# A change to a kernel

A Trainium2 kernel in Tile for eight cores. Each change is traced through the code before it is run; then its result is given, and at the end why.

## The reference

~~~python
import jax, jax.numpy as jnp
from jax import lax
import numpy as np
D_MODEL = 2048
BATCH = 1
SEQ = 512
DEPTH = 1
CHUNK = 64
Q_BLOCK = 128
SB_HEADS = 8
SB_HEAD_DIM = 128
SB_WIDTH = SB_HEADS * SB_HEAD_DIM
SGU_GROUPS = 8
SGU_GROUP_DIM = 128
SGU_WIDTH = SGU_GROUPS * SGU_GROUP_DIM
SGU_LEN = 128
D_FF = 4 * D_MODEL
IN_COLS = 3 * SB_WIDTH + 2 * SGU_WIDTH + 2 * D_MODEL
EPS = 1e-6
kernel_name = "hybrid_stickbreak_sgu_block"
def rms_norm(x, g):
    xf = x.astype(jnp.float32)
    y = xf * lax.rsqrt(jnp.mean(xf * xf, axis=-1, keepdims=True) + EPS)
    return (y * g.astype(jnp.float32)).astype(x.dtype)
def layer_norm(x, g, b):
    xf = x.astype(jnp.float32)
    mu = jnp.mean(xf, axis=-1, keepdims=True)
    xc = xf - mu
    y = xc * lax.rsqrt(jnp.mean(xc * xc, axis=-1, keepdims=True) + EPS)
    return (y * g.astype(jnp.float32) + b.astype(jnp.float32)).astype(x.dtype)
def stick_breaking_attention(q, k, v):
    seq = q.shape[2]
    scale = SB_HEAD_DIM ** -0.5
    outs = []
    for blk in range(seq // Q_BLOCK):
        q0 = blk * Q_BLOCK
        kend = q0 + Q_BLOCK
        qb = q[:, :, q0:kend].astype(jnp.float32)
        kb = k[:, :, :kend].astype(jnp.float32)
        vb = v[:, :, :kend]
        z = jnp.einsum('bhtd,bhsd->bhts', qb, kb) * scale
        t_idx = q0 + jnp.arange(Q_BLOCK)[:, None]
        s_idx = jnp.arange(kend)[None, :]
        past = s_idx < t_idx
        log_keep = jnp.where(past, jax.nn.log_sigmoid(-z), 0.0)
        tail = lax.cumsum(log_keep, axis=3, reverse=True) - log_keep
        log_a = jax.nn.log_sigmoid(z) + tail
        a = jnp.where(past, jnp.exp(log_a), 0.0)
        outs.append(jnp.einsum('bhts,bhsd->bhtd', a.astype(v.dtype), vb))
    return jnp.concatenate(outs, axis=2)
def spatial_gating(u, v, ln_g, ln_b, w_s, b_s):
    bsz, seq, _ = v.shape
    v = layer_norm(v, ln_g, ln_b)
    vc = v.reshape(bsz, seq // SGU_LEN, SGU_LEN, SGU_GROUPS, SGU_GROUP_DIM)
    pos = jnp.arange(SGU_LEN)
    mask = (pos[None, :] // CHUNK) <= (pos[:, None] // CHUNK)
    w = jnp.where(mask[None], w_s, jnp.zeros_like(w_s))
    mixed = jnp.einsum('gij,bcjgd->bcigd', w, vc) + b_s.T[:, :, None]
    return u * mixed.reshape(bsz, seq, SGU_WIDTH)
def setup_float32(seed: int = 0) -> dict:
    key = jax.random.key(0)
    ks = jax.random.split(key, 16)
    f32 = jnp.float32
    nrm = lambda k, shape, s: jax.random.normal(k, shape, f32) * s
    return {
        "x": nrm(ks[0], (BATCH, SEQ, D_MODEL), 1.0),
        "g_mix": 1.0 + nrm(ks[1], (DEPTH, D_MODEL), 0.05),
        "w_in": nrm(ks[2], (DEPTH, D_MODEL, IN_COLS), D_MODEL ** -0.5),
        "g_q": 1.0 + nrm(ks[3], (DEPTH, SB_HEADS, SB_HEAD_DIM), 0.05),
        "g_k": 1.0 + nrm(ks[4], (DEPTH, SB_HEADS, SB_HEAD_DIM), 0.05),
        "sgu_ln_g": 1.0 + nrm(ks[5], (DEPTH, SGU_WIDTH), 0.05),
        "sgu_ln_b": nrm(ks[6], (DEPTH, SGU_WIDTH), 0.02),
        "w_spatial": nrm(ks[7], (DEPTH, SGU_GROUPS, SGU_LEN, SGU_LEN), SGU_LEN ** -0.5),
        "b_spatial": 1.0 + nrm(ks[8], (DEPTH, SGU_GROUPS, SGU_LEN), 0.05),
        "w_oa": nrm(ks[9], (DEPTH, SB_WIDTH, D_MODEL), SB_WIDTH ** -0.5),
        "w_ob": nrm(ks[10], (DEPTH, SGU_WIDTH, D_MODEL), SGU_WIDTH ** -0.5),
        "w_out": nrm(ks[11], (DEPTH, D_MODEL, D_MODEL), D_MODEL ** -0.5),
        "g_ff": 1.0 + nrm(ks[12], (DEPTH, D_MODEL), 0.05),
        "w_ff1": nrm(ks[13], (DEPTH, D_MODEL, D_FF), D_MODEL ** -0.5),
        "w_ff2": nrm(ks[14], (DEPTH, D_FF, D_MODEL), D_FF ** -0.5),
    }
def reference_float32(x, g_mix, w_in, g_q, g_k, sgu_ln_g, sgu_ln_b, w_spatial, b_spatial,
              w_oa, w_ob, w_out, g_ff, w_ff1, w_ff2):
    bsz, seq, _ = x.shape
    splits = [SB_WIDTH, 2 * SB_WIDTH, 3 * SB_WIDTH,
              3 * SB_WIDTH + SGU_WIDTH, 3 * SB_WIDTH + 2 * SGU_WIDTH,
              3 * SB_WIDTH + 2 * SGU_WIDTH + D_MODEL]
    for l in range(DEPTH):
        h = rms_norm(x, g_mix[l])
        proj = h @ w_in[l]
        q, k, v_sb, u, v_sg, gate_a, gate_b = jnp.split(proj, splits, axis=-1)
        q = rms_norm(q.reshape(bsz, seq, SB_HEADS, SB_HEAD_DIM), g_q[l])
        k = rms_norm(k.reshape(bsz, seq, SB_HEADS, SB_HEAD_DIM), g_k[l])
        v_sb = v_sb.reshape(bsz, seq, SB_HEADS, SB_HEAD_DIM)
        o = stick_breaking_attention(q.transpose(0, 2, 1, 3), k.transpose(0, 2, 1, 3),
                                     v_sb.transpose(0, 2, 1, 3))
        y_a = o.transpose(0, 2, 1, 3).reshape(bsz, seq, SB_WIDTH) @ w_oa[l]
        u = jax.nn.gelu(u, approximate=False)
        v_sg = jax.nn.gelu(v_sg, approximate=False)
        s = spatial_gating(u, v_sg, sgu_ln_g[l], sgu_ln_b[l], w_spatial[l], b_spatial[l])
        y_b = s @ w_ob[l]
        merged = jax.nn.sigmoid(gate_a) * y_a + jax.nn.sigmoid(gate_b) * y_b
        x = x + merged @ w_out[l]
        h2 = rms_norm(x, g_ff[l])
        x = x + jnp.square(jax.nn.relu(h2 @ w_ff1[l])) @ w_ff2[l]
    return x
_drawn_inputs = setup_float32
def setup_float32(seed=0):
    import zlib
    import numpy as np
    out = dict(_drawn_inputs(seed))
    spreads = {}
    factors = {'g_q': 7.947, 'g_k': 7.617, 'sgu_ln_g': 3.799, 'sgu_ln_b': 8.0, 'b_spatial': 3.626}
    for name, (base, spread) in spreads.items():
        noise = np.random.default_rng([zlib.crc32(name.encode()), seed]).standard_normal(out[name].shape)
        drawn = base * np.exp(spread * noise) if base else spread * noise
        out[name] = __import__('jax').numpy.asarray(drawn.astype(out[name].dtype))
    for name, factor in factors.items():
        out[name] = (out[name] * factor).astype(out[name].dtype)
    return out
def setup_inputs():
    return {k: jnp.asarray(v).astype(jnp.bfloat16) for k, v in setup_float32(0).items()}
def reference(**inputs):
    out = reference_float32(**{k: v.astype(jnp.float32) for k, v in inputs.items()})
    return jax.tree.map(lambda v: v.astype(jnp.bfloat16), out)
~~~

## The kernel

This version passes the check below.

~~~python
import concourse.bass as bass
from concourse import mybir
BF = mybir.dt.bfloat16
F32 = mybir.dt.float32
ALU = mybir.AluOpType
ACT = mybir.ActivationFunctionType
CORES = ("core_a", "core_b", "hbm")
GROUPS = [list(range(8))]
EPS = 1e-6
NEG = -30000.0
def input_shard_spec():
    return {
        "x": (None, None, CORES),
        "g_mix": (None, CORES),
        "g_q": (None, CORES, None),
        "g_k": (None, CORES, None),
        "sgu_ln_g": (None, CORES),
        "sgu_ln_b": (None, CORES),
        "w_spatial": (None, CORES, None, None),
        "b_spatial": (None, CORES, None),
        "w_oa": (None, None, CORES),
        "w_ob": (None, None, CORES),
        "w_out": (None, None, CORES),
        "g_ff": (None, CORES),
        "w_ff1": (None, None, CORES),
        "w_ff2": (None, None, CORES),
    }
def kernel(tc, ins, outs):
    nc = tc.nc
    PE, V, S, G, SP = nc.tensor, nc.vector, nc.scalar, nc.gpsimd, nc.sync
    out = outs[0]
    x = ins["x"]
    ET = mybir.EngineType
    DEP = mybir.DependencyInfo(mybir.DependencyClass.Sync, mybir.DependencyReason.DATA)
    with (
        tc.sbuf_pool(name="const", bufs=1) as cp,
        tc.sbuf_pool(name="acts", bufs=1) as ap_,
        tc.sbuf_pool(name="tmp", bufs=4) as tp,
        tc.psum_pool(name="mm", bufs=4) as mmp,
        tc.psum_pool(name="zz", bufs=2) as zzp,
        tc.psum_pool(name="sm", bufs=2) as smp,
        tc.manual_schedule(engines={ET.PE, ET.Activation, ET.DVE, ET.SP}),
    ):
        last = {}
        T = {}
        waiting = []
        def defer(n, fn):
            waiting.append([n, fn])
        def MM(*a, **k):
            last["pe"] = PE.matmul(*a, **k)
            for w in waiting:
                w[0] -= 1
            while waiting and waiting[0][0] <= 0:
                waiting.pop(0)[1]()
        def TR(*a):
            last["pe"] = PE.transpose(*a)
        def mm(dt=F32, shape=None):
            return mmp.tile(shape or [128, 512], dt, name="mm", tag="mm")
        def sm(shape, dt=F32):
            return smp.tile(shape, dt, name="sm", tag="sm")
        def A(i, shape, name):
            return ap_.tile(shape, BF, name=name, tag=f"A{i}")
        xo = ap_.tile([128, 4, 256], BF, name="xo")
        S.dma_start(out=xo[:], in_=x[0].rearrange("(t p) c -> p t c", p=128))
        pid = SP.partition_id()
        w_in = ins["w_in"]
        sp_loads = []
        def load_win(tile, c0, col, n):
            for kh in range(2):
                d = SP.dma_start(
                    out=tile[:, kh * 8:(kh + 1) * 8, c0:c0 + n],
                    in_=w_in[0, kh * 1024:(kh + 1) * 1024, bass.ds(pid * n + col, n)].rearrange("(k p) c -> p k c", p=128),
                )
                sp_loads.append(d)
        stag = cp.tile([128, 128], BF, name="stag")
        stag2 = cp.tile([128, 128], BF, name="stag2")
        zer = cp.tile([128, 512], BF, name="zer")
        V.memset(stag[:], 0.0)
        V.memset(zer[:], 0.0)
        S.dma_start(out=stag[0:2, :], in_=ins["g_mix"][0, :].rearrange("(k p) -> k p", p=128))
        S.preload_act_table_set("gelu_and_others")
        onesf = cp.tile([128, 128], F32, name="onesf")
        V.memset(onesf[:], 1.0)
        identf = cp.tile([128, 128], F32, name="identf")
        G.affine_select(out=identf[:], in_=onesf[:], compare_op=ALU.is_equal, fill=0.0, base=0, pattern=[[-1, 128]], channel_multiplier=1)
        ident = cp.tile([128, 128], BF, name="ident")
        V.tensor_copy(ident[:], identf[:])
        mhalf = cp.tile([128, 4], F32, name="mhalf")
        V.memset(mhalf[:], -0.5)
        V.memset(stag2[:], 0.0)
        w_ga = A(4, [128, 16, 256], "w_ga")
        w_vv = A(5, [128, 16, 256], "w_vv")
        w_qk = A(6, [128, 16, 256], "w_qk")
        w_gb = A(7, [128, 16, 256], "w_gb")
        w_u = ap_.tile([128, 16, 128], BF, name="w_u", tag="G0")
        load_win(w_ga, 0, 5120, 256)
        def load_rest(behind):
            first = len(sp_loads)
            load_win(w_qk, 0, 0, 128)
            load_win(w_qk, 128, 1024, 128)
            load_win(w_vv, 0, 2048, 128)
            load_win(w_vv, 128, 4096, 128)
            load_win(w_u, 0, 3072, 128)
            load_win(w_gb, 0, 7168, 256)
            tc.add_manual_dep(sp_loads[first].ins, behind.ins.name, DEP, reason="the x exchange goes first")
        wsp = cp.tile([128, 128], BF, name="wsp")
        rows = cp.tile([1, 1, 128], BF, name="rows")
        def load_small():
            G.dma_start(out=stag2[0:1, :], in_=ins["g_q"][0, :, :])
            G.dma_start(out=stag2[1:2, :], in_=ins["g_k"][0, :, :])
            G.dma_start(out=stag2[2:3, :], in_=ins["sgu_ln_g"][:, :])
            G.dma_start(out=stag2[3:5, :], in_=ins["g_ff"][0, :].rearrange("(k p) -> k p", p=128))
            G.dma_start(out=wsp[:], in_=ins["w_spatial"][0, 0, :, :])
            G.dma_start(out=stag2[5:6, :], in_=ins["sgu_ln_b"][:, :])
            G.dma_start(out=rows[:, 0, :], in_=ins["b_spatial"][0, :, :])
        w_ab = ap_.tile([128, 2, 8, 256], BF, name="w_ab", tag="w_ab")
        w_ob, w_oa = w_ab[:, 0], w_ab[:, 1]
        w1 = [ap_.tile([128, 16, 256], BF, name=f"w1_{i}") for i in range(4)]
        w2 = [ap_.tile([128, 8, 2, 256], BF, name="w2_0")]
        queue = []
        def later(dst, src):
            queue.append((dst, src))
        def halves(tile, src, n):
            r = src.rearrange("(k p) c -> p k c", p=128)
            for kh in range(2):
                later(tile[:, kh * n:(kh + 1) * n, :], r[:, kh * n:(kh + 1) * n, :])
        later(w_ob, ins["w_ob"][0].rearrange("(k p) c -> p k c", p=128))
        later(w_oa, ins["w_oa"][0].rearrange("(k p) c -> p k c", p=128))
        def later_wo():
            T["w_o"] = ap_.tile([128, 16, 256], BF, name="w_o", tag="w_o")
            r_ = ins["w_out"][0].rearrange("(k p) c -> p k c", p=128)
            for kh in (1, 0):
                queue.insert(2, (T["w_o"][:, kh * 8:(kh + 1) * 8, :], r_[:, kh * 8:(kh + 1) * 8, :]))
        for i in range(4):
            halves(w1[i], ins["w_ff1"][0, :, i * 256:(i + 1) * 256], 8)
        def later_w2(i):
            for j in range(2):
                later(w2[i][:, :, j, :], ins["w_ff2"][0].rearrange("(r f j p) c -> p f j r c", r=8, f=4, j=2, p=128)[:, i, j])
        def pace(n=1):
            for _ in range(n):
                if queue:
                    dst, src = queue.pop(0)
                    d = SP.dma_start(out=dst, in_=src)
                    tc.add_manual_dep(d.ins, last["pe"].ins.name, DEP, reason="pace the weight loads")
        pc = cp.tile([128, 2], F32, name="pc")
        pc2 = cp.tile([128, 8], F32, name="pc2")
        gq = cp.tile([128, 1], F32, name="gq")
        trif = cp.tile([128, 128], F32, name="trif")
        tri = cp.tile([128, 128], BF, name="tri")
        mneg = cp.tile([128, 128], BF, name="mneg")
        nones = cp.tile([128, 128], BF, name="nones")
        epsc = cp.tile([128, 1], F32, name="epsc")
        nident = cp.tile([128, 128], BF, name="nident")
        onesm = cp.tile([128, 128], BF, name="onesm")
        gk, lng, gff, nlnb = pc2[:, 1:2], pc2[:, 2:3], pc2[:, 3:5], pc2[:, 6:7]
        G.affine_select(out=trif[:], in_=onesf[:], compare_op=ALU.is_ge, fill=0.0, base=0, pattern=[[-1, 128]], channel_multiplier=1)
        def warmup(warm, n):
            for _ in range(n):
                PE.matmul(warm[:], zer[:, 0:128], zer[:], start=True, stop=True)
        def first_consts():
            ps = sm([128, 128], BF)
            TR(ps[:], stag[:], ident[:])
            V.tensor_copy(pc[:], ps[:, 0:2])
        def more_consts():
            V.tensor_scalar(tri[:], trif[:], -1.0, None, ALU.mult)
            V.tensor_scalar(mneg[:], trif[:], NEG, None, ALU.mult)
            V.memset(epsc[:], EPS)
            V.memset(onesm[:], 1.0 / 128.0)
        cur = {}
        def open_group(outs_, n):
            cur["cm"] = tc.collective(replica_groups=GROUPS, shared_outs=outs_, sems=n)
            cur["cc"] = cur["cm"].__enter__()
            cur["i"] = 0
        def close_group():
            cur["cm"].__exit__(None, None, None)
        def allgather(dst, src):
            cc, i = cur["cc"], cur["i"]
            cur["i"] += 1
            cc.remote_dma_broadcast_einops(dst, src, remote_sem=cc.sems[i], repeat="R p f -> S p R f")
            cc.wait_inc(cc.sems[i], 16, acquire=[dst])
        xT = [A(2, [128, 2, 8, 2, 128], "xT0"), A(3, [128, 8, 2, 2, 128], "xT1")]
        x_snd = ap_.tile([128, 4, 2, 128], BF, name="x_snd", tag="xsnd")
        ssq = cp.tile([128, 4], F32, name="ssq")
        ssq_all = cp.tile([128, 8, 4], F32, name="ssq_all")
        r = cp.tile([128, 4], F32, name="r")
        rT = cp.tile([128, 512], F32, name="rT")
        def xk(h, k):
            return xT[0][:, :, k // 2, k % 2, :] if h == 0 else xT[1][:, k // 2, :, k % 2, :]
        def xkt(tb, k):
            return xT[0][:, tb, k // 2, k % 2, :] if tb < 2 else xT[1][:, k // 2, tb - 2, k % 2, :]
        def prep(tb):
            pt = mm(BF, [128, 2, 128])
            for m in range(2):
                TR(pt[:, m, :], xo[:, tb, m * 128:(m + 1) * 128], ident[:])
            d = V.tensor_tensor(x_snd[:, tb], pt[:], pc[:].unsqueeze(2).to_broadcast([128, 2, 128]), ALU.mult)
            if tb < 2:
                allgather(xT[0][:, tb].rearrange("p r m t -> p r (m t)"), x_snd[:, tb].rearrange("p m t -> p (m t)"))
            elif tb == 3:
                allgather(xT[1][:].rearrange("p r b m t -> p r (b m t)"), x_snd[:, 2:4].rearrange("p b m t -> p (b m t)"))
            jk = tp.tile([128, 256], BF, name="jk0", tag="jk", bufs=2)
            S.activation(jk[:], xo[:, tb, :], ACT.Square, accum_out=ssq[:, tb:tb + 1])
            return d
        def stat():
            V.tensor_reduce(r[:], ssq_all[:].rearrange("p r t -> p t r"), mybir.AxisListType.X, ALU.add)
            V.tensor_scalar(r[:], r[:], 1.0 / 2048.0, EPS, ALU.mult, ALU.add)
            G.tensor_tensor(r[:], r[:], mhalf[:], ALU.pow)
        rd = [cp.tile([128, 2, 128], BF, name=f"rd{h}") for h in range(2)]
        def rdiag(h):
            for b in range(2):
                rc = r[:, 2 * h + b:2 * h + b + 1]
                V.tensor_scalar(rd[h][:, b], nident[:], rc, None, ALU.mult)
        def rbc(h):
            ps = sm([128, 256])
            MM(ps[:], nones[:], rd[h][:].rearrange("p a b -> p (a b)"), start=True, stop=True)
            V.tensor_copy(rT[:, hs(h)], ps[:])
        def hs(h):
            return slice(h * 256, h * 256 + 256)
        def rTb(h):
            return rT[:, hs(h)].unsqueeze(1).to_broadcast([128, 2, 256])
        def proj(ps, w, h, m):
            for k in range(16):
                MM(ps, w[:, k, m * 128:(m + 1) * 128], xk(h, k), start=(k == 0), stop=(k == 15))
        tga = ap_.tile([128, 2, 2, 256], F32, name="tga")
        tgb = ap_.tile([128, 2, 2, 256], F32, name="tgb")
        def gate_evac(ps, tg, h):
            V.tensor_tensor(tg[:, h], ps[:], rTb(h), ALU.mult)
        def gate_tanh(tg, h):
            S.activation(tg[:, h], tg[:, h], ACT.Tanh, scale=0.5)
        v_sb = ap_.tile([128, 4, 128], BF, name="v_sb")
        vg = ap_.tile([128, 4, 128], F32, name="vg")
        st = cp.tile([128, 4, 2], F32, name="st")
        def vv(tb):
            ps = mm(F32, [128, 256])
            for k in range(16):
                MM(ps[:], xkt(tb, k), w_vv[:, k, :], start=(k == 0), stop=(k == 15))
            S.mul(vg[:, tb, :], ps[:, 128:256], r[:, tb:tb + 1])
            V.tensor_scalar(v_sb[:, tb, :], ps[:, 0:128], r[:, tb:tb + 1], None, ALU.mult)
        def vgelu():
            for tb in range(4):
                S.activation(vg[:, tb, :], vg[:, tb, :], ACT.Gelu, accum_out=st[:, tb, 0:1])
                jk = tp.tile([128, 128], F32, name="jk", tag="jk", bufs=2)
                V.scalar_tensor_tensor(jk[:], vg[:, tb, :], 1.0, vg[:, tb, :], ALU.mult, ALU.mult, accum_out=st[:, tb, 1:2])
        st_all = cp.tile([128, 8, 8], F32, name="st_all")
        tot = cp.tile([128, 8], F32, name="tot")
        mom = cp.tile([128, 4], F32, name="mom")
        rstd = cp.tile([128, 4], F32, name="rstd")
        vn = ap_.tile([128, 4, 128], BF, name="vn")
        def ln_exchange():
            allgather(st_all[:], st[:].rearrange("p a b -> p (a b)"))
        def ln_stats():
            V.tensor_reduce(tot[:], st_all[:].rearrange("p r a -> p a r"), mybir.AxisListType.X, ALU.add)
            V.scalar_tensor_tensor(rstd[:], tot[:, 0:8:2], 1.0 / 1048576.0, tot[:, 0:8:2], ALU.mult, ALU.mult)
            V.scalar_tensor_tensor(rstd[:], tot[:, 1:8:2], 1.0 / 1024.0, rstd[:], ALU.mult, ALU.subtract)
            V.tensor_scalar(rstd[:], rstd[:], 0.0, EPS, ALU.max, ALU.add)
            G.tensor_tensor(rstd[:], rstd[:], mhalf[:], ALU.pow)
            V.tensor_scalar(mom[:], tot[:, 0:8:2], 1.0 / 1024.0, None, ALU.mult)
        def ln_apply():
            for tb in range(4):
                V.tensor_scalar(vn[:, tb, :], vg[:, tb, :], mom[:, tb:tb + 1], rstd[:, tb:tb + 1], ALU.subtract, ALU.mult)
        wT = cp.tile([128, 128], BF, name="wT")
        bias2 = cp.tile([128, 128], F32, name="bias2")
        def spatial_consts():
            ps = sm([128, 128], BF)
            TR(ps[:], stag2[:], ident[:])
            V.tensor_copy(pc2[:], ps[:, 0:8])
            V.tensor_scalar(gq[:], pc2[:, 0:1], 128.0 ** -0.5, None, ALU.mult)
            V.tensor_scalar(nlnb, pc2[:, 5:6], -1.0, None, ALU.mult)
        def spatial_consts1():
            ps = sm([128, 128], BF)
            TR(ps[:], wsp[:], ident[:])
            V.tensor_copy(wT[:], ps[:])
            V.memset(wT[64:128, 0:64], 0.0)
        nrow = cp.tile([128, 128], F32, name="nrow")
        def spatial_consts2():
            ps = sm([128, 2, 128])
            MM(ps[:, 0], nones[:], wT[:], start=True, stop=True)
            MM(ps[:, 1], nones[0:1, :], rows[:, 0, :], start=True, stop=True)
            V.tensor_scalar(nrow[:], ps[:, 1], -1.0, None, ALU.mult)
            V.scalar_tensor_tensor(bias2[:], ps[:, 0], nlnb, nrow[:], ALU.mult, ALU.add)
        qn = ap_.tile([128, 512], BF, name="qn")
        kn = ap_.tile([128, 512], BF, name="kn")
        qs = [None, None]
        sq = [None, None]
        facs = [None, None]
        def qk_evac(h, ps):
            qs[h] = tp.tile([128, 2, 256], F32, name="qs", tag="f2")
            V.tensor_tensor(qs[h][:], ps[:], rTb(h), ALU.mult)
            sq[h] = tp.tile([128, 512], BF, name="sq", tag="b1", bufs=6)
            S.activation(sq[h][:], qs[h][:].rearrange("p a b -> p (a b)"), ACT.Square)
        def qk_norm(h):
            ms = sm([128, 512])
            MM(ms[:], onesm[:], sq[h][:], start=True, stop=True)
            fac = facs[h] = tp.tile([128, 2, 256], F32, name="fac", tag="f2")
            facf = fac[:].rearrange("p a b -> p (a b)")
            S.activation(facf, ms[:], ACT.Ln, bias=epsc[:, 0:1])
            S.activation(facf, facf, ACT.Exp, scale=-0.5)
        def qk_scale(h):
            fac = facs[h]
            V.scalar_tensor_tensor(qn[:, hs(h)], qs[h][:, 0, :], gq[:, 0:1], fac[:, 0, :], ALU.mult, ALU.mult)
            V.scalar_tensor_tensor(kn[:, hs(h)], qs[h][:, 1, :], gk, fac[:, 1, :], ALU.mult, ALU.mult)
        ug = ap_.tile([128, 512], F32, name="ug")
        def uproj(h):
            ps = mm(F32, [128, 256])
            proj(ps[:], w_u, h, 0)
            V.tensor_tensor(ug[:, hs(h)], ps[:], rT[:, hs(h)], ALU.mult)
        def ugelu():
            S.activation(ug[:], ug[:], ACT.Gelu)
        o_snd = ap_.tile([128, 2, 256], BF, name="o_snd")
        s_snd = ap_.tile([128, 512], BF, name="s_snd")
        def sgu():
            ps = sm([128, 4, 128])
            for b in range(4):
                MM(ps[:, b, :], vn[:, b, :], wT[:], start=True, stop=True)
            t1 = tp.tile([128, 4, 128], F32, name="t1", tag="f2")
            V.scalar_tensor_tensor(t1[:], ps[:], lng, bias2[:].unsqueeze(1).to_broadcast([128, 4, 128]), ALU.mult, ALU.add)
            for h in range(2):
                V.tensor_tensor(s_snd[:, hs(h)], t1[:, 2 * h:2 * h + 2].rearrange("p a b -> p (a b)"), ug[:, hs(h)], ALU.mult)
            for h in range(2):
                allgather(T["s_all"][:, h], s_snd[:, hs(h)])
        class Att:
            def __init__(self, h):
                self.h, self.nb = h, 2 * h + 2
                self.width = [512] * h + [384]
                self.hi, self.at, self.z, self.m, self.sp = [], [], [], [], []
                self.cols = []
                for sb in range(self.nb):
                    t0 = 128 if sb == self.nb - 1 else 0
                    self.cols.append((sb // 2, (sb % 2) * 256, 256 - t0, t0))
            def scores(self, p):
                h = self.h
                if h == 0:
                    zt = mm()
                else:
                    zt = zzp.tile([128, 512], F32, name="zz", tag="zz")
                self.z.append(zt)
                for sb in (2 * p, 2 * p + 1):
                    _, c0, n, t0 = self.cols[sb]
                    first = sb % 2 == 0
                    diag = sb >= 2 * h
                    MM(zt[:, c0:c0 + n], kn[:, sb * 128:(sb + 1) * 128], qn[:, h * 256 + t0:h * 256 + 256], start=first, stop=not diag, skip_group_check=True)
                    if diag:
                        MM(zt[:, c0:c0 + 128], ident[:], mneg[:], start=False, stop=True, skip_group_check=True)
            def soft_a(self, p):
                w, z = self.width[p], self.z[p]
                m = tp.tile([128, 512], F32, name="att_m", tag="f2")
                V.tensor_scalar(m[:, 0:w], z[:, 0:w], 30.0, None, ALU.min)
                S.activation(m[:, 0:w], m[:, 0:w], ACT.Exp)
                S.activation(m[:, 0:w], m[:, 0:w], ACT.Ln, bias=1.0)
                self.m.append(m)
            def soft_b(self, p):
                w, z, m = self.width[p], self.z[p], self.m[p]
                sp = tp.tile([128, 512], F32, name="att_sp", tag="f2")
                V.tensor_tensor(sp[:, 0:w], m[:, 0:w], z[:, 0:w], ALU.max)
                a = tp.tile([128, 512], BF, name="att_hi", tag="b1", bufs=6)
                V.tensor_copy(a[:, 0:w], sp[:, 0:w])
                self.hi.append(a)
                self.sp.append(sp)
            def soft_c(self, p):
                w = self.width[p]
                V.tensor_tensor(self.m[p][:, 0:w], self.sp[p][:, 0:w], self.hi[p][:, 0:w], ALU.subtract)
            def tails(self):
                nb, cols = self.nb, self.cols
                for sb in range(nb - 1, -1, -1):
                    p, c0, n, t0 = cols[sb]
                    zt = self.z[p]
                    MM(zt[:, c0:c0 + n], tri[:], self.hi[p][:, c0:c0 + n], start=False, stop=sb == nb - 1, skip_group_check=True)
                    for s2 in range(sb + 1, nb):
                        p2, c2, n2, t2 = cols[s2]
                        d = t2 - t0
                        MM(zt[:, c0 + d:c0 + d + n2], nones[:], self.hi[p2][:, c2:c2 + n2], start=False, stop=s2 == nb - 1, skip_group_check=True)
                    if sb % 2 == 0:
                        w = self.width[p]
                        a = tp.tile([128, 512], BF, name="att_a", tag="at", bufs=2)
                        m = self.m[p]
                        V.tensor_tensor(m[:, 0:w], zt[:, 0:w], m[:, 0:w], ALU.subtract)
                        S.activation(a[:, 0:w], m[:, 0:w], ACT.Exp)
                        self.at.insert(0, a)
            def values(self):
                h = self.h
                po = sm([128, 256])
                for sb, (p, c0, n, t0) in enumerate(self.cols):
                    MM(po[:, t0:256], v_sb[:, sb, :], self.at[p][:, c0:c0 + n], start=(sb == 0), stop=(sb == self.nb - 1))
                V.tensor_copy(o_snd[:, h, :], po[:])
                allgather(T["o_all"][:, h], o_snd[:, h, :])
        m_snd = ap_.tile([128, 2, 2, 256], BF, name="m_snd")
        m_all = [None, None]
        def merge_a(h):
            pa = mm(F32, [128, 2, 256])
            for m in range(2):
                for k in range(8):
                    MM(pa[:, m, :], w_oa[:, k, m * 128:(m + 1) * 128], T["o_all"][:, h, k, :], start=(k == 0), stop=(k == 7))
            V.scalar_tensor_tensor(tga[:, h], tga[:, h], 1.0, pa[:], ALU.add, ALU.mult)
        def merge_b(h):
            for m in range(2):
                pb = mm(F32, [128, 256])
                for k in range(8):
                    MM(pb[:], w_ob[:, k, m * 128:(m + 1) * 128], T["s_all"][:, h, k, :], start=(k == 0), stop=(k == 7))
                tb_ = tp.tile([128, 256], F32, name="mb", tag="f1", bufs=2)
                V.scalar_tensor_tensor(tb_[:], tgb[:, h, m, :], 1.0, pb[:], ALU.add, ALU.mult)
                V.tensor_tensor(m_snd[:, h, m, :], tb_[:], tga[:, h, m, :], ALU.add)
                allgather(m_all[h][:, m], m_snd[:, h, m, :])
        xn = ap_.tile([128, 4, 256], BF, name="xn")
        g_all = [None, None]
        sx = cp.tile([128, 4], F32, name="sx")
        sx_all = cp.tile([128, 8, 4], F32, name="sx_all")
        rr2 = cp.tile([128, 4], F32, name="rr2")
        def wout(h):
            def send(b):
                tb = 2 * h + b
                pt = sm([128, 2, 128], BF)
                for m in range(2):
                    TR(pt[:, m, :], xn[:, tb, m * 128:(m + 1) * 128], ident[:])
                V.tensor_tensor(T["g_snd"][:, tb], pt[:], gff.unsqueeze(2).to_broadcast([128, 2, 128]), ALU.mult)
                allgather(g_all[h][:, b], T["g_snd"][:, tb].rearrange("p a b -> p (a b)"))
                if tb == 3:
                    allgather(sx_all[:], sx[:])
                    close_group()
            for b in range(2):
                tb = 2 * h + b
                ps = mm(F32, [128, 256])
                n = 0
                for m in range(2):
                    for rk in range(8):
                        MM(ps[:], m_all[h][:, m, rk, b * 128:(b + 1) * 128], T["w_o"][:, rk * 2 + m, :], start=(n == 0), stop=(n == 15))
                        n += 1
                V.scalar_tensor_tensor(xn[:, tb, :], ps[:], 0.5, xo[:, tb, :], ALU.mult, ALU.add)
                jk = tp.tile([128, 256], BF, name="jk2", tag="jk", bufs=2)
                S.activation(jk[:], xn[:, tb, :], ACT.Square, accum_out=sx[:, tb:tb + 1])
                defer(8, lambda b=b: send(b))
        def ff_scale():
            V.tensor_reduce(rr2[:], sx_all[:].rearrange("p r t -> p t r"), mybir.AxisListType.X, ALU.add)
            V.tensor_scalar(rr2[:], rr2[:], 1.0 / 2048.0, EPS, ALU.mult, ALU.add)
            V.reciprocal(rr2[:], rr2[:])
        act_tag = [[2, 3, 4, 5], [6, 7, 0, 1]]
        act_all = [None, None]
        def ff1(h):
            for fp in range(4):
                ps = mm(F32, [128, 2, 2, 128])
                for j in range(2):
                    for k in range(16):
                        MM(ps[:, j], w1[fp][:, k, j * 128:(j + 1) * 128],
                           g_all[h][:, :, k // 2, (k % 2) * 128:(k % 2) * 128 + 128], start=(k == 0), stop=(k == 15))
                if h == 0 and fp == 0:
                    for hh in range(2):
                        act_all[hh] = [A(act_tag[hh][f], [128, 8, 512], f"act{hh}{f}") for f in range(4)]
                    open_group([a[:] for hh in range(2) for a in act_all[hh]], 8)
                a = tp.tile([128, 512], BF, name="ft", tag="ft", bufs=3)
                pf = ps[:].rearrange("p a b c -> p (a b c)")
                rl = tp.tile([128, 512], F32, name="rl", tag="f2")
                S.activation(rl[:], pf, ACT.Relu)
                V.tensor_tensor(a[:], rl[:], pf, ALU.mult)
                allgather(act_all[h][fp][:], a[:])
                yield fp
        y_snd = ap_.tile([128, 4, 256], BF, name="y_snd")
        def ff2(tb):
            h, b = tb // 2, tb % 2
            if tb == 0:
                for hh in range(2):
                    full[hh] = ap_.tile([128, 2, 2048], BF, name=f"full{hh}", tag=("G0", "o_all")[hh])
                open_group([f[:] for f in full], 8)
            f = full[h][:, b, :].rearrange("p (r c) -> p r c", r=8)
            o = out[0, tb * 128:(tb + 1) * 128, :].rearrange("p (r c) -> p r c", r=8)
            for c0, c1 in (((0, 256),) if tb < 3 else ((0, 64), (64, 128), (128, 192), (192, 224), (224, 256))):
                ps = mm(F32, [128, c1 - c0])
                n = 0
                for fp in range(4):
                    for rk in range(8):
                        for j in range(2):
                            MM(ps[:], act_all[h][fp][:, rk, j * 256 + b * 128:j * 256 + b * 128 + 128], w2[fp][:, rk, j, c0:c1], start=(n == 0), stop=(n == 63))
                            n += 1
                V.scalar_tensor_tensor(y_snd[:, tb, c0:c1], ps[:], rr2[:, tb:tb + 1], xn[:, tb, c0:c1], ALU.mult, ALU.add)
                for p0, p1 in ((0, 128),):
                    allgather(f[p0:p1, :, c0:c1], y_snd[p0:p1, tb, c0:c1])
                    SP.dma_start(out=o[p0:p1, :, c0:c1], in_=f[p0:p1, :, c0:c1])
        full = [None, None]
        T["o_all"] = ap_.tile([128, 2, 8, 256], BF, name="o_all", tag="o_all")
        T["s_all"] = ap_.tile([128, 2, 8, 256], BF, name="s_all", tag="s_all")
        open_group([xT[0][:], xT[1][:], ssq_all[:]], 4)
        first_consts()
        for tb in range(4):
            d = prep(tb)
        allgather(ssq_all[:], ssq[:])
        close_group()
        load_rest(d)
        load_small()
        warmup(zzp.tile([128, 512], F32, name="warm", tag="zz"), 7)
        V.memset(nones[:], -1.0)
        V.tensor_scalar(nident[:], identf[:], -1.0, None, ALU.mult)
        more_consts()
        stat()
        rdiag(0)
        rdiag(1)
        pg = [mm(F32, [128, 2, 256]) for _ in range(2)]
        for tb in range(4):
            h, b = tb // 2, tb % 2
            for m in range(2):
                for k in range(16):
                    MM(pg[h][:, m, b * 128:(b + 1) * 128], w_ga[:, k, m * 128:(m + 1) * 128], xkt(tb, k), start=(k == 0), stop=(k == 15))
        def evac(h):
            rbc(h)
            gate_evac(pg[h], tga, h)
            gate_tanh(tga, h)
        ps = mm(F32, [128, 2, 256])
        ps2 = mm(F32, [128, 2, 256])
        defer(4, lambda: evac(0))
        defer(12, lambda: evac(1))
        proj(ps[:, 0, :], w_qk, 0, 0)
        proj(ps2[:, 0, :], w_qk, 1, 0)
        S.preload_act_table_set("natural_log_exp_and_others")
        for h in range(2):
            m_all[h] = A(h, [128, 2, 8, 256], f"m_all{h}")
        open_group([T["o_all"][:], T["s_all"][:], st_all[:], m_all[0][:], m_all[1][:]], 9)
        defer(4, spatial_consts)
        defer(10, spatial_consts1)
        proj(ps[:, 1, :], w_qk, 0, 1)
        qk_evac(0, ps)
        defer(12, lambda: qk_norm(0))
        spatial_consts2()
        later_wo()
        proj(ps2[:, 1, :], w_qk, 1, 1)
        pace(2)
        qk_evac(1, ps2)
        qk_scale(0)
        att = [Att(0), Att(1)]
        defer(12, lambda: qk_norm(1))
        vv(0)
        pace(2)
        qk_scale(1)
        att[0].scores(0)
        att[0].soft_a(0)
        att[0].soft_b(0)
        vv(1)
        pace(2)
        att[1].scores(0)
        att[1].soft_a(0)
        att[0].soft_c(0)
        att[1].scores(1)
        att[1].soft_a(1)
        def mid():
            att[0].tails()
            att[1].soft_b(0)
            att[1].soft_b(1)
            att[1].soft_c(1)
            att[1].soft_c(0)
        defer(16, mid)
        vv(2)
        pace(2)
        defer(26, att[0].values)
        vv(3)
        defer(16, att[1].tails)
        uproj(0)
        S.preload_act_table_set("gelu_and_others")
        vgelu()
        ln_exchange()
        uproj(1)
        ugelu()
        defer(10, att[1].values)
        ps = mm(F32, [128, 2, 256])
        proj(ps[:, 0, :], w_gb, 0, 0)
        ln_stats()
        proj(ps[:, 1, :], w_gb, 0, 1)
        pace(2)
        gate_evac(ps, tgb, 0)
        gate_tanh(tgb, 0)
        ln_apply()
        ps = mm(F32, [128, 2, 256])
        defer(20, sgu)
        proj(ps[:, 0, :], w_gb, 1, 0)
        proj(ps[:, 1, :], w_gb, 1, 1)
        gate_evac(ps, tgb, 1)
        gate_tanh(tgb, 1)
        pace(1)
        merge_a(0)
        merge_b(0)
        pace(1)
        merge_a(1)
        for h in range(2):
            g_all[h] = ap_.tile([128, 2, 8, 256], BF, name=f"g_all{h}", tag=("G0", "o_all")[h])
        merge_b(1)
        close_group()
        open_group([g_all[0][:], g_all[1][:], sx_all[:]], 5)
        T["g_snd"] = ap_.tile([128, 4, 2, 128], BF, name="g_snd", tag="xsnd")
        wout(0)
        wout(1)
        w2.append(ap_.tile([128, 8, 2, 256], BF, name="w2_1", tag="w_ab"))
        w2.append(ap_.tile([128, 8, 2, 256], BF, name="w2_2", tag="s_all"))
        w2.append(ap_.tile([128, 8, 2, 256], BF, name="w2_3", tag="w_o"))
        for i in range(4):
            later_w2(i)
        for h in range(2):
            for fp in ff1(h):
                if h == 0:
                    pace(2)
        close_group()
        assert not queue, len(queue)
        ff_scale()
        for tb in range(4):
            ff2(tb)
        close_group()
~~~

## The check

Each version is built for the chip and then run in the instruction-level simulator with its race detector on. The run must end, and the outputs must be finite and agree with the reference within bounds. A version can fail by a data race, a semaphore race, a deadlock, NaN or inf, wrong values, a read of memory that it has not written, or a refusal by the build. The simulator fills memory that was never written with NaN and refuses most reads of bytes that still belong to an earlier tile. Tile gives a tile its slot at its first write; tiles of one tag take their slots in the order in which the code first writes them, while other ready work may be reordered; a deadlock over slots is found when the kernel is built.

## Change 1, to the kernel above

~~~diff
--- before.py
+++ after.py
@@ -61,7 +61,9 @@
         def A(i, shape, name):
             return ap_.tile(shape, BF, name=name, tag=f"A{i}")
         xo = ap_.tile([128, 4, 256], BF, name="xo")
-        S.dma_start(out=xo[:], in_=x[0].rearrange("(t p) c -> p t c", p=128))
+        xr = x[0].rearrange("(t p) c -> p t c", p=128)
+        S.dma_start(out=xo[:, 0:1], in_=xr[:, 0:1])
+        S.dma_start(out=xo[:, 1:4], in_=xr[:, 1:4])
         pid = SP.partition_id()
         w_in = ins["w_in"]
         sp_loads = []
@@ -72,19 +74,18 @@
                     in_=w_in[0, kh * 1024:(kh + 1) * 1024, bass.ds(pid * n + col, n)].rearrange("(k p) c -> p k c", p=128),
                 )
                 sp_loads.append(d)
-        stag = cp.tile([128, 128], BF, name="stag")
+        pc = cp.tile([128, 2], BF, name="pc")
+        S.dma_start(out=pc[:], in_=ins["g_mix"][0, :].rearrange("(k p) -> p k", p=128))
+        S.preload_act_table_set("gelu_and_others")
         stag2 = cp.tile([128, 128], BF, name="stag2")
         zer = cp.tile([128, 512], BF, name="zer")
-        V.memset(stag[:], 0.0)
-        V.memset(zer[:], 0.0)
-        S.dma_start(out=stag[0:2, :], in_=ins["g_mix"][0, :].rearrange("(k p) -> k p", p=128))
-        S.preload_act_table_set("gelu_and_others")
         onesf = cp.tile([128, 128], F32, name="onesf")
         V.memset(onesf[:], 1.0)
+        V.memset(zer[:], 0.0)
         identf = cp.tile([128, 128], F32, name="identf")
         G.affine_select(out=identf[:], in_=onesf[:], compare_op=ALU.is_equal, fill=0.0, base=0, pattern=[[-1, 128]], channel_multiplier=1)
         ident = cp.tile([128, 128], BF, name="ident")
-        V.tensor_copy(ident[:], identf[:])
+        id_op = V.tensor_copy(ident[:], identf[:])
         mhalf = cp.tile([128, 4], F32, name="mhalf")
         V.memset(mhalf[:], -0.5)
         V.memset(stag2[:], 0.0)
@@ -93,8 +94,14 @@
         w_qk = A(6, [128, 16, 256], "w_qk")
         w_gb = A(7, [128, 16, 256], "w_gb")
         w_u = ap_.tile([128, 16, 128], BF, name="w_u", tag="G0")
-        load_win(w_ga, 0, 5120, 256)
-        def load_rest(behind):
+        def load_ga(k0, k1):
+            return SP.dma_start(
+                out=w_ga[:, k0:k1, :],
+                in_=w_in[0, k0 * 128:k1 * 128, bass.ds(pid * 256 + 5120, 256)].rearrange("(k p) c -> p k c", p=128),
+            )
+        load_ga(0, 8)
+        load_ga(8, 12)
+        def load_rest():
             first = len(sp_loads)
             load_win(w_qk, 0, 0, 128)
             load_win(w_qk, 128, 1024, 128)
@@ -102,7 +109,7 @@
             load_win(w_vv, 128, 4096, 128)
             load_win(w_u, 0, 3072, 128)
             load_win(w_gb, 0, 7168, 256)
-            tc.add_manual_dep(sp_loads[first].ins, behind.ins.name, DEP, reason="the x exchange goes first")
+            tc.add_manual_dep(sp_loads[first].ins, last["pe"].ins.name, DEP, reason="the x exchange goes first")
         wsp = cp.tile([128, 128], BF, name="wsp")
         rows = cp.tile([1, 1, 128], BF, name="rows")
         def load_small():
@@ -110,9 +117,11 @@
             G.dma_start(out=stag2[1:2, :], in_=ins["g_k"][0, :, :])
             G.dma_start(out=stag2[2:3, :], in_=ins["sgu_ln_g"][:, :])
             G.dma_start(out=stag2[3:5, :], in_=ins["g_ff"][0, :].rearrange("(k p) -> k p", p=128))
-            G.dma_start(out=wsp[:], in_=ins["w_spatial"][0, 0, :, :])
+            d1 = G.dma_start(out=wsp[:], in_=ins["w_spatial"][0, 0, :, :])
             G.dma_start(out=stag2[5:6, :], in_=ins["sgu_ln_b"][:, :])
-            G.dma_start(out=rows[:, 0, :], in_=ins["b_spatial"][0, :, :])
+            d2 = G.dma_start(out=rows[:, 0, :], in_=ins["b_spatial"][0, :, :])
+            for d_ in (d1, d2):
+                tc.add_manual_dep(d_.ins, id_op.ins.name, DEP, reason="the identity goes first")
         w_ab = ap_.tile([128, 2, 8, 256], BF, name="w_ab", tag="w_ab")
         w_ob, w_oa = w_ab[:, 0], w_ab[:, 1]
         w1 = [ap_.tile([128, 16, 256], BF, name=f"w1_{i}") for i in range(4)]
@@ -142,7 +151,6 @@
                     dst, src = queue.pop(0)
                     d = SP.dma_start(out=dst, in_=src)
                     tc.add_manual_dep(d.ins, last["pe"].ins.name, DEP, reason="pace the weight loads")
-        pc = cp.tile([128, 2], F32, name="pc")
         pc2 = cp.tile([128, 8], F32, name="pc2")
         gq = cp.tile([128, 1], F32, name="gq")
         trif = cp.tile([128, 128], F32, name="trif")
@@ -157,10 +165,6 @@
         def warmup(warm, n):
             for _ in range(n):
                 PE.matmul(warm[:], zer[:, 0:128], zer[:], start=True, stop=True)
-        def first_consts():
-            ps = sm([128, 128], BF)
-            TR(ps[:], stag[:], ident[:])
-            V.tensor_copy(pc[:], ps[:, 0:2])
         def more_consts():
             V.tensor_scalar(tri[:], trif[:], -1.0, None, ALU.mult)
             V.tensor_scalar(mneg[:], trif[:], NEG, None, ALU.mult)
@@ -178,30 +182,32 @@
             cur["i"] += 1
             cc.remote_dma_broadcast_einops(dst, src, remote_sem=cc.sems[i], repeat="R p f -> S p R f")
             cc.wait_inc(cc.sems[i], 16, acquire=[dst])
-        xT = [A(2, [128, 2, 8, 2, 128], "xT0"), A(3, [128, 8, 2, 2, 128], "xT1")]
-        x_snd = ap_.tile([128, 4, 2, 128], BF, name="x_snd", tag="xsnd")
+        xT = [A(2, [128, 2, 8, 256], "xT0"), A(3, [128, 2, 8, 264], "xT1")]
+        x_snd = ap_.tile([128, 1032], BF, name="x_snd", tag="xsnd")
         ssq = cp.tile([128, 4], F32, name="ssq")
-        ssq_all = cp.tile([128, 8, 4], F32, name="ssq_all")
+        ssq_all = xT[1][:, 1, :, 256:264]
         r = cp.tile([128, 4], F32, name="r")
         rT = cp.tile([128, 512], F32, name="rT")
         def xk(h, k):
-            return xT[0][:, :, k // 2, k % 2, :] if h == 0 else xT[1][:, k // 2, :, k % 2, :]
+            return xT[h][:, :, k // 2, (k % 2) * 128:(k % 2) * 128 + 128]
         def xkt(tb, k):
-            return xT[0][:, tb, k // 2, k % 2, :] if tb < 2 else xT[1][:, k // 2, tb - 2, k % 2, :]
+            return xT[tb // 2][:, tb % 2, k // 2, (k % 2) * 128:(k % 2) * 128 + 128]
         def prep(tb):
             pt = mm(BF, [128, 2, 128])
             for m in range(2):
                 TR(pt[:, m, :], xo[:, tb, m * 128:(m + 1) * 128], ident[:])
-            d = V.tensor_tensor(x_snd[:, tb], pt[:], pc[:].unsqueeze(2).to_broadcast([128, 2, 128]), ALU.mult)
-            if tb < 2:
-                allgather(xT[0][:, tb].rearrange("p r m t -> p r (m t)"), x_snd[:, tb].rearrange("p m t -> p (m t)"))
-            elif tb == 3:
-                allgather(xT[1][:].rearrange("p r b m t -> p r (b m t)"), x_snd[:, 2:4].rearrange("p b m t -> p (b m t)"))
+            d = V.tensor_tensor(x_snd[:, tb * 256:tb * 256 + 256].rearrange("p (m t) -> p m t", m=2), pt[:], pc[:].unsqueeze(2).to_broadcast([128, 2, 128]), ALU.mult)
             jk = tp.tile([128, 256], BF, name="jk0", tag="jk", bufs=2)
             S.activation(jk[:], xo[:, tb, :], ACT.Square, accum_out=ssq[:, tb:tb + 1])
+            n = 256
+            if tb == 3:
+                n = 264
+                V.tensor_copy(x_snd[:, 1024:1028], ssq[:])
+                V.tensor_tensor(x_snd[:, 1028:1032], ssq[:], x_snd[:, 1024:1028], ALU.subtract)
+            allgather(xT[tb // 2][:, tb % 2, :, 0:n], x_snd[:, tb * 256:tb * 256 + n])
             return d
         def stat():
-            V.tensor_reduce(r[:], ssq_all[:].rearrange("p r t -> p t r"), mybir.AxisListType.X, ALU.add)
+            V.tensor_reduce(r[:], ssq_all.rearrange("p r (e t) -> p t r e", e=2), mybir.AxisListType.XY, ALU.add)
             V.tensor_scalar(r[:], r[:], 1.0 / 2048.0, EPS, ALU.mult, ALU.add)
             G.tensor_tensor(r[:], r[:], mhalf[:], ALU.pow)
         rd = [cp.tile([128, 2, 128], BF, name=f"rd{h}") for h in range(2)]
@@ -457,10 +463,10 @@
             if tb == 0:
                 for hh in range(2):
                     full[hh] = ap_.tile([128, 2, 2048], BF, name=f"full{hh}", tag=("G0", "o_all")[hh])
-                open_group([f[:] for f in full], 8)
+                open_group([f[:] for f in full], 6)
             f = full[h][:, b, :].rearrange("p (r c) -> p r c", r=8)
             o = out[0, tb * 128:(tb + 1) * 128, :].rearrange("p (r c) -> p r c", r=8)
-            for c0, c1 in (((0, 256),) if tb < 3 else ((0, 64), (64, 128), (128, 192), (192, 224), (224, 256))):
+            for c0, c1 in (((0, 256),) if tb < 3 else ((0, 112), (112, 208), (208, 256))):
                 ps = mm(F32, [128, c1 - c0])
                 n = 0
                 for fp in range(4):
@@ -475,15 +481,15 @@
         full = [None, None]
         T["o_all"] = ap_.tile([128, 2, 8, 256], BF, name="o_all", tag="o_all")
         T["s_all"] = ap_.tile([128, 2, 8, 256], BF, name="s_all", tag="s_all")
-        open_group([xT[0][:], xT[1][:], ssq_all[:]], 4)
-        first_consts()
-        for tb in range(4):
-            d = prep(tb)
-        allgather(ssq_all[:], ssq[:])
+        open_group([xT[0][:], xT[1][:]], 4)
+        warm = zzp.tile([128, 512], F32, name="warm", tag="zz")
+        warmup(warm, 4)
+        evs = [prep(tb) for tb in range(4)]
         close_group()
-        load_rest(d)
+        d = load_ga(12, 16)
+        tc.add_manual_dep(d.ins, evs[1].ins.name, DEP, reason="the first x exchange goes first")
         load_small()
-        warmup(zzp.tile([128, 512], F32, name="warm", tag="zz"), 7)
+        warmup(warm, 9)
         V.memset(nones[:], -1.0)
         V.tensor_scalar(nident[:], identf[:], -1.0, None, ALU.mult)
         more_consts()
@@ -496,6 +502,8 @@
             for m in range(2):
                 for k in range(16):
                     MM(pg[h][:, m, b * 128:(b + 1) * 128], w_ga[:, k, m * 128:(m + 1) * 128], xkt(tb, k), start=(k == 0), stop=(k == 15))
+                    if tb == 0 and m == 0 and k == 0:
+                        load_rest()
         def evac(h):
             rbc(h)
             gate_evac(pg[h], tga, h)
~~~

### Trace

1. The hunks, in order.
 - The `xo` load splits in two, `xo[:, 0:1]` and `xo[:, 1:4]`, both on the scalar queue.
 - `stag`, its memset and its load go. `pc` becomes a BF `[128, 2]` tile loaded by DMA from `g_mix` as `(k p) -> p k`. The memset of `zer` moves behind `onesf`, and `id_op` names the identity copy.
 - `load_win(w_ga, ...)` becomes `load_ga(0, 8)`, `load_ga(8, 12)` and later `load_ga(12, 16)`. `load_rest` takes its dependency from `last["pe"]`.
 - Two Pool DMAs (`wsp`, `rows`) get a dependency on `id_op`.
 - The F32 `pc` and `first_consts` go.
 - `xT0`, `xT1` and `x_snd` change shape; `ssq_all` becomes a view of `xT[1]`; `xk`, `xkt`, `prep` and `stat` follow.
 - The last group opens with 6 semaphores, and tb 3 uses three column pieces.
 - The start order changes: 4 warm matmuls, the preps, `load_ga(12, 16)`, 9 more warm matmuls. `load_rest()` is called inside the gate loop.

2. `xo` split. Does every reader of `xo[:, tb]` wait for the right DMA? Together the two DMAs write blocks 0 and 1 to 3, which is the whole tile. Tile tracks the accesses of each tile, so `TR` on block 0 follows the first and blocks 1 to 3 the second. The last reader is `wout`, `xo[:, tb, :]`, long after. Covered.

3. `pc` by DMA. `ins["g_mix"][0, :]` holds 256 elements per core (2048 / 8), so `(k p) -> p k` with p=128 gives `[128, 2]`, matching the tile. Element (p, k) is `g[k*128+p]`, the same value that the transpose of `stag[0:2, :]` gave. Source and destination are both bf16, so there is no cast, which the scalar queue's hardware descriptors could not do. The source's last dim has step 128, so it lowers to one descriptor per element: 256 descriptors over 16 engines, 16 each, far below 65,535. Runs of two bytes are slow but legal. Whether the builder rejects a non-contiguous last dim is worth asking: the kernel's `x[0].rearrange` loads all keep a contiguous last dim. The Trainium skill's DMA page says a strided last dim "lowers to one descriptor per element" and offers that as a cost, not a refusal. So the open point is only a possible builder flag, which no printed line shows.

4. `pc` as an operand. It is read in `V.tensor_tensor(x_snd..., pt[:], pc[:].unsqueeze(2).to_broadcast([128, 2, 128]), ALU.mult)`. `pt` is bf16 in PSUM, `pc` bf16 in SBUF, the output bf16 in SBUF: one PSUM input, legal. Numerically `pc` was bf16 data copied to F32, so nothing is lost. No other `pc` reader remains; `gk, lng, gff, nlnb` use `pc2`. No `stag` reader remains, since `spatial_consts` transposes `stag2`.

5. Order of first names. `id_op` is assigned before `load_small` is called. `warmup` reads `zer`, memset on DVE before the identity copy; Tile orders PE behind it. `zer` and `onesf` are both written before use.

6. `load_ga`. The source is `w_in[0, k0*128:k1*128, bass.ds(pid*256+5120, 256)]`, which equals `pid*n+col` with n=256 and col=5120. Rows 0–1023, 1024–1535 and 1536–2047 cover k 0–7, 8–11 and 12–15. The destination shapes are `[128, 8, 256]` and `[128, 4, 256]`. All 16 k are filled before their readers. The old code put these in `sp_loads`; now `sp_loads` starts empty, so `first = len(sp_loads)` is 0 and `sp_loads[0]` is the first `w_qk` load. Good.

7. SP order against a cycle. SP issues `load_ga` 0–8 and 8–12, then `load_ga(12, 16)` behind `evs[1]`, then `load_rest` behind the first gate matmul. That matmul, tb=0 m=0 k=0, needs `w_ga[:, 0]` (first load) and `xT[0]` block 0 (gather 0). It does not need k 12–15, nor anything later on SP. `evs[1]` is the DVE multiply of prep 1, which needs only `xo`, `pc` and `ident`. No wait loops back. But is a broadcast issued by an engine that sits behind these SP waits? `cc.remote_dma_broadcast_einops` is called on `cc`, and its engine does not show; it was called before the same kind of SP wait in the old text as well, where the wait on `behind` (prep 3) preceded it. Now the new wait is on the first gate matmul, which itself needs gather 0 from all cores. In code order all four gathers come before `load_ga(12, 16)` and before `load_rest`, and SP is a manually scheduled engine, so even on SP they precede these waits. Closed by `evs = [prep(tb) for tb in range(4)]` standing first.

8. `last["pe"]` in `load_rest`. The call stands after the `MM` at k == 0, so `last["pe"]` is that gate matmul, which `MM` has just set. `waiting` is empty there, so no deferred function overwrites it.

9. Pool. `load_small` runs after `close_group`; Pool is absent from the manual set, so Pool work may be reordered. `d1` and `d2` wait on `id_op`, which needs `identf` from a Pool `affine_select`. That select needs only `onesf`. With the dependency known to the scheduler, the DMAs cannot be put ahead of the select in a blocking way, since an instruction is ordered after what it depends on. No cycle.

10. Slots of A2 and A3. `xT1` is `[128, 2, 8, 264]`: 2·8·264·2 = 8448 bytes per partition, against 8192 before. Other users of A3 are `[128, 8, 512]` bf16, 8192. So the tag grows by 256 bytes. `x_snd` is 1032·2 = 2064 bytes against 2048; `g_snd` shares the tag at 2048. `ssq_all` leaves (128 bytes), `stag` leaves (256 bytes), `pc` shrinks by 4. The padding granule can change the numbers slightly: A3 grows 256, xsnd at most 128 if rounded; against that `ssq_all` gives back 128, `stag` 256. The net is about zero or negative, with no growth.

11. The total is near the limit, so the granule matters. Per partition of padded sizes: xsnd 2064 rounds to 2080 with a 32-byte granule, giving +32; A3 +256. Sum +288 against −256 (`stag`) and −128 (`ssq_all`) gives −96. With 128-byte rounding it is +384 against −384 and `pc` unchanged: zero. Either way the sum does not exceed the passing one.

12. Gather shapes in `prep`. For tb 0–2, n=256: destination `xT[tb//2][:, tb%2, :, 0:256]` is `[128, 8, 256]`, source `x_snd[:, tb*256:tb*256+256]` `[128, 256]`. For tb=3, n=264: source 768 to 1032, destination `[128, 8, 264]`. The pattern "R p f -> S p R f" holds with p=128, R=8. For tb=2 the destination row is strided by 264 with run 256; strided destinations also occur in `f[p0:p1, :, c0:c1]`. Semaphores: four gathers i=0..3 in a group of 4; the old group used tb0, tb1, tb3 and ssq, also four. The columns 256:264 of block 0 in `xT1` are never written; is any read? `xk` reads only `(k%2)*128` up to 256, and `ssq_all = xT[1][:, 1, :, 256:264]` reads block 1. The unwritten bytes are not touched.

13. `xk` as a matmul moving operand: `xT[h][:, :, k//2, ...]` is `[128, 2, 128]`, free size 256, into `ps[:, 0, :]` of 256. Order is (tb, token), as before. With h=1 the block step is 8·264 = 2112 elements, within 16 bits. `xkt(2, k)` and `xkt(3, k)` give `[128, 128]`. Value mapping: for x_snd block tb, m at offset m·128, so channel k = rank·2 + m with k//2 = rank and k%2 = m. The old indexing agrees.

14. `ssq` in bf16 halves. `V.tensor_copy(x_snd[:, 1024:1028], ssq[:])` writes the rounded value, then `ssq - hi` rounded to bf16. Is the subtraction of an F32 and a bf16 input legal? The kernel has `tensor_tensor(self.m[p]..., self.sp[p]..., self.hi[p]..., ALU.subtract)` with F32 and bf16 inputs, and the engine computes in fp32. The pair carries about 16 bits: relative error near 2^-17. The sum comes out right. The readers of `ssq` follow the four `accum_out` writes: the tb=3 `S.activation` is written before the copy in code order, so Tile's dependency holds. No DVE/ACT cycle: ACT's Square needs only `xo`, and the jk slots (bufs=2) are free when older Squares finish on ACT itself.

15. `stat`. `ssq_all.rearrange("p r (e t) -> p t r e", e=2)` splits 8 into e=2, t=4: element e·4+t, so e=0 is hi[t] and e=1 lo[t], as stored at 1024:1028 and 1028:1032. Reducing XY leaves `[128, 4]` in `r`, F32. Input bf16, output F32, so no low-precision accumulation. Strides: t 1, r 264, e 4, three free dims and the partition: four dims in all. Legal.

16. The acquire of `ssq_all`. It is a view, not its own tile; `open_group([xT[0][:], xT[1][:]], 4)` shares both parents. `cc.wait_inc(cc.sems[3], 16, acquire=[dst])` acquires `xT[1][:, 1, :, 0:264]`, which includes columns 256:264, so the reduce follows the tb=3 wait. Readers of `xT1` block 0 follow sems[2]. Could the box of gather 2, block 0 offset 0–2111, overlap block 1, offset 2112–4223? It does not.

17. Reuse of A3: the next writers come in ff1 as `act00`(A2), `act01`(A3). The remote writes from other cores into that slot need every core to have finished reading; the group with `act_all` as shared outs is opened after `ff1`'s first matmuls, as before. `xT1` now also has `stat` as an early reader. Tile release covers it. `x_snd` is released when its sends finish; `g_snd` then takes the slot in `send`, many groups later.

18. PSUM. `warm` now holds a zz slot from before the preps; `zz` has bufs=2 and `att[1].scores(0)`, `scores(1)` need two slots. `warm` is one tile written 4 + 9 times by PE and read by none, as before; its release follows its last matmul. All 13 warm matmuls stand before those scores. `first_consts` gave up an `sm` slot. `mm` has bufs=4: four `pt` tiles in prep, then pg ×2, then ps, ps2. `pt` is read by DVE only, released after the multiply. With `prep(0)` to `prep(3)` filling the four slots, pg[0] waits for prep 0's DVE op. Fine.

19. PE order: warm 4, preps, warm 9, gate. The 9 warm matmuls need only `zer`. `TR` needs `ident`. Nothing circular.

20. The last group. Counts: tb 0, 1, 2 one gather each, tb 3 three: 3 + 3 = 6 = `open_group(..., 6)`. Pieces (0,112), (112,208), (208,256) tile 256 exactly; matmul N 112, 96, 48. PSUM tiles `[128, 112]` take one bank each. `i` runs 0 to 5, in range. The bf16 runs of 224, 192 and 96 bytes are short for the DMA but legal; offsets are even.

21. `evac` and the rest are unchanged in order; `rdiag` still uses `r` after `stat`. The removed `ssq` gather took its wait with it; the fourth semaphore now serves the tb=3 gather.

22. Forecast. No fault was found. The riskiest new access is the read of `ssq_all` through the view `xT[1][:, 1, :, 256:264]`, closed by `cc.wait_inc(..., acquire=[dst])` with n = 264 for tb=3. What remains open is the element-wise `g_mix` load, which the Trainium skill prices but does not forbid, and the SP wait on a gate matmul, closed in step 7. A pass is expected.

Verdict before the run: it passes the check (chance of passing: 77 in 100).

### Result

The version passed the check.

## Why change 1 passed

A near version produced NaN or inf:

~~~text
concourse.bass_interp.WorkerFailure: Worker process crashed during simulation: 1 (exit code 1), 4 (exit code 1), 7 (exit code 1), 8 (exit code 1)
Worker 1 raised bass_rust.NonfiniteError: x_snd_161 has 1 nan elements, 0.002959280303030303%
(The other workers' errors are in this exception's `raised`, and on stderr.)
~~~

From that version to this one:

~~~diff
--- before.py
+++ after.py
@@ -185,6 +185,6 @@
         xT = [A(2, [128, 2, 8, 256], "xT0"), A(3, [128, 2, 8, 264], "xT1")]
         x_snd = ap_.tile([128, 1032], BF, name="x_snd", tag="xsnd")
-        ssq = x_snd[:, 1024:1032].bitcast(F32)
-        ssq_all = xT[1][:, 1, :, 256:264].bitcast(F32)
+        ssq = cp.tile([128, 4], F32, name="ssq")
+        ssq_all = xT[1][:, 1, :, 256:264]
         r = cp.tile([128, 4], F32, name="r")
         rT = cp.tile([128, 512], F32, name="rT")
@@ -200,9 +200,13 @@
             jk = tp.tile([128, 256], BF, name="jk0", tag="jk", bufs=2)
             S.activation(jk[:], xo[:, tb, :], ACT.Square, accum_out=ssq[:, tb:tb + 1])
-            n = 264 if tb == 3 else 256
+            n = 256
+            if tb == 3:
+                n = 264
+                V.tensor_copy(x_snd[:, 1024:1028], ssq[:])
+                V.tensor_tensor(x_snd[:, 1028:1032], ssq[:], x_snd[:, 1024:1028], ALU.subtract)
             allgather(xT[tb // 2][:, tb % 2, :, 0:n], x_snd[:, tb * 256:tb * 256 + n])
             return d
         def stat():
-            V.tensor_reduce(r[:], ssq_all.rearrange("p r t -> p t r"), mybir.AxisListType.X, ALU.add)
+            V.tensor_reduce(r[:], ssq_all.rearrange("p r (e t) -> p t r e", e=2), mybir.AxisListType.XY, ALU.add)
             V.tensor_scalar(r[:], r[:], 1.0 / 2048.0, EPS, ALU.mult, ALU.add)
             G.tensor_tensor(r[:], r[:], mhalf[:], ALU.pow)
~~~

The place most likely to break was the sum of squares that now rides in the tail of the bf16 `x_snd`. In the near version `ssq = x_snd[:, 1024:1032].bitcast(F32)` laid four fp32 words over eight bf16 slots, and the tb=3 broadcast sent them as bf16.

The message says `x_snd_161 has 1 nan elements, 0.002959280303030303%`. One element of 33792 is that percentage, and 33792 is 128 × 264, the size of the tb=3 slice `x_snd[:, 768:1032]`. So the check read the slice by its bf16 dtype. The passing version computes the same first 256 columns and the same sums and stays finite, so the NaN lay in the eight tail columns and the sum itself was finite. The high half of a finite fp32 word cannot read as a bf16 NaN. The element was therefore the low half of one fp32 sum, mantissa bits that read as an all-ones bf16 exponent with a non-zero fraction.

The passing version keeps `ssq` in its own F32 tile and writes real bf16 numbers: `V.tensor_copy(x_snd[:, 1024:1028], ssq[:])` and the remainder from `ALU.subtract`. `stat` adds both halves over e and r, so about 16 bits of the sum survive. The copy and the subtract write all eight tail columns before `allgather`, and the wait's `acquire=[dst]` covers columns 256:264, so `stat` reads them only after the count arrives.

The message states no rule. That the simulator tests the sent operand for NaN in the dtype of the view through which it is read, here bf16 since the send takes no bitcast, is inferred from the element count and from the broadcast being the only reader of that slice. A plain byte move would carry those bits intact; the near version was not run on a chip.

The trace in hindsight. The deciding steps were 14 to 16: hi and lo halves, the `(e t)` split, and the acquire over the tail. Step 14 did not see that the bf16 pair also keeps raw fp32 bits out of a bf16 transfer.

Step 7 says "the old text ... where the wait on `behind` (prep 3) preceded it"; that clause is false, since in the old code the four `prep` calls and the `ssq` gather precede `load_rest(d)`. Step 17 says that `g_snd` takes the slot "many groups later"; it is written in the third group, two after the x exchange, and the order still holds. Step 18 says "pg[0] waits for prep 0's DVE op"; that holds, four `pt` tiles fill `mm`. Step 11's "total is near the limit" rests on no printed total.

The pass settles the element-wise `g_mix` load for the builder, and the SP wait on a gate matmul.

To carry over. When fp32 statistics are packed into the tail of a bf16 transfer, check whether raw halves can read as bf16 NaN; a high part plus a bf16 remainder, summed by the receiver, avoids that.
